# A change to a kernel

A Trainium2 kernel in raw Bass for eight cores. Each change is traced through the code before it is run; then its result is given, and at the end why.

## The inputs

From the reference program:

~~~python
D_MODEL = 1024
BATCH = 2
SEQ = 8192
DEPTH = 1
GRID_W = 64
CTX_LEN = 256
HEAD_DIM = 64
N_Q_HEADS = 8
N_KV_HEADS = 2
GQA_GROUP = N_Q_HEADS // N_KV_HEADS
WINDOW = 128
BLOCK = 128
ROPE_BASE = 10000.0
ROPE_PAIRS = HEAD_DIM // 4
N_GMLP_GROUPS = 8
GMLP_GROUP_DIM = 64
GMLP_WIDTH = N_GMLP_GROUPS * GMLP_GROUP_DIM
CHUNK = 128
FFN_HIDDEN = ((8 * D_MODEL // 3 + 255) // 256) * 256
Q_W = N_Q_HEADS * HEAD_DIM
KV_W = N_KV_HEADS * HEAD_DIM
IN_SPLITS = (Q_W, Q_W + KV_W, Q_W + 2 * KV_W, Q_W + 2 * KV_W + GMLP_WIDTH,
             Q_W + 2 * KV_W + 2 * GMLP_WIDTH, Q_W + 2 * KV_W + 2 * GMLP_WIDTH + D_MODEL)
IN_W = Q_W + 2 * KV_W + 2 * GMLP_WIDTH + 2 * D_MODEL
LN_EPS = 1e-5
NEG_INF = -1e30
DEEPNORM_ALPHA = (2 * DEPTH) ** 0.25
DEEPNORM_BETA = (8 * DEPTH) ** -0.25
kernel_name = 'hybrid_window_gqa_gmlp_dit_block'
def setup_inputs(seed: int = 0) -> dict:
    key = jax.random.key(seed)
    ks = jax.random.split(key, 21)
    f32 = jnp.float32
    def nrm(k, shape, s):
        return jax.random.normal(k, shape, f32) * s
    return {
        'x': nrm(ks[0], (BATCH, SEQ, D_MODEL), 1.0),
        'c': nrm(ks[1], (BATCH, D_MODEL), 1.0),
        'ctx': nrm(ks[2], (BATCH, CTX_LEN, D_MODEL), 1.0),
        'c_ctx': nrm(ks[3], (D_MODEL,), 1.0),
        'w_ada': nrm(ks[4], (DEPTH, D_MODEL, 6 * D_MODEL), 0.5 * D_MODEL ** -0.5),
        'b_ada': nrm(ks[5], (DEPTH, 6 * D_MODEL), 0.02),
        'w_in': nrm(ks[6], (DEPTH, D_MODEL, IN_W), D_MODEL ** -0.5),
        'attn_sink': nrm(ks[7], (DEPTH, N_Q_HEADS), 0.5),
        'gmlp_ln_g': 1.0 + nrm(ks[8], (DEPTH, GMLP_WIDTH), 0.02),
        'gmlp_ln_b': nrm(ks[9], (DEPTH, GMLP_WIDTH), 0.02),
        'w_spatial': nrm(ks[10], (DEPTH, N_GMLP_GROUPS, CHUNK, CHUNK), CHUNK ** -0.5),
        'b_spatial': 1.0 + nrm(ks[11], (DEPTH, N_GMLP_GROUPS, CHUNK), 0.02),
        'w_branch_a': nrm(ks[12], (DEPTH, Q_W, D_MODEL), Q_W ** -0.5),
        'w_branch_b': nrm(ks[13], (DEPTH, GMLP_WIDTH, D_MODEL), GMLP_WIDTH ** -0.5),
        'w_out': nrm(ks[14], (DEPTH, D_MODEL, D_MODEL), DEEPNORM_BETA * D_MODEL ** -0.5),
        'ln1_g': 1.0 + nrm(ks[15], (DEPTH, D_MODEL), 0.02),
        'ln1_b': nrm(ks[16], (DEPTH, D_MODEL), 0.02),
        'w_ffn_in': nrm(ks[17], (DEPTH, D_MODEL, 2 * FFN_HIDDEN), D_MODEL ** -0.5),
        'w_ffn_out': nrm(ks[18], (DEPTH, FFN_HIDDEN, D_MODEL), DEEPNORM_BETA * FFN_HIDDEN ** -0.5),
        'ln2_g': 1.0 + nrm(ks[19], (DEPTH, D_MODEL), 0.02),
        'ln2_b': nrm(ks[20], (DEPTH, D_MODEL), 0.02),
    }
~~~

## The kernel

This version passes the check below. Parts that the changes do not touch are left out, as marked.

~~~python
import numpy as np
from contextlib import ExitStack
import concourse.bass as bass
import concourse.mybir as mybir
from concourse.bass_utils import run_bass_kernel_spmd
F32 = mybir.dt.float32
BF16 = mybir.dt.bfloat16
AF = mybir.ActivationFunctionType
ALU = mybir.AluOpType
NCORES = 8
D = 1024
T = 2048
NT = 16
TH = 2304
NTH = 18
CTX = 256
FFH = 2816
NF = 22
FG = 2
NR = NF // FG
ALPHA = 2.0 ** 0.25
EPS = 1e-5
# ... lines 23 to 25 left out
class Sched:
# ... lines 27 to 32 left out
    def _resolve(self, eng, deps):
# ... lines 34 to 44 left out
        for (p, t) in flat:
            if self.waited[eng].get(p, 0) >= t:
                continue
            self.waited[eng][p] = t
            ws.append((p, t))
        return ws
    def op(self, eng, fn, deps=(), sig=True):
        ws = self._resolve(eng, deps)
        tick = None
        if sig:
            self.cnt[eng] += 1
            tick = (eng, self.cnt[eng])
        self.q[eng].append((ws, fn, eng if sig else None, 1))
        return tick
    def dma(self, eng, fn, key, deps=()):
        ws = self._resolve(eng, deps)
        self.dmacnt[key] = self.dmacnt.get(key, 0) + 16
        self.q[eng].append((ws, fn, 'dma:' + key, 16))
        return ('dma:' + key, self.dmacnt[key])
# ... lines 64 to 70 left out
    def emit(self, nc, es):
        sems = {}
        for e in self.ENG:
            sems[e] = es.enter_context(nc.semaphore("s_" + e))
        for k in self.dmacnt:
            sems['dma:' + k] = es.enter_context(nc.semaphore("d_" + k))
# ... lines 77 to 97 left out
    def alloc(self, dtype, shape, at=None):
        esz = 4 if dtype == F32 else 2
        n = int(np.prod(shape))
        nb = (n * esz + 63) // 64 * 64
        if at is None:
            off = self.top
            self.top += nb
        else:
            off = at
        assert off + nb <= self.nbytes, ("arena overflow", off, nb, self.nbytes)
        a = self.t[:, off // 2: off // 2 + n * esz // 2]
        if dtype == F32:
            a = a.bitcast(F32)
        if len(shape) == 2:
            a = a.rearrange('p (a b) -> p a b', a=shape[0])
        elif len(shape) == 3:
            a = a.rearrange('p (a b c) -> p a b c', a=shape[0], b=shape[1])
        return a, off, nb
def run_pipeline(stages, n_items, hook=None):
    K = len(stages)
    for it in range(n_items + K - 1):
# ... lines 119 to 124 left out
def build_nc(debug_stop=None):
    nc = bass.Bass("TRN2", target_bir_lowering=False)
    es = ExitStack()
    S = Sched()
    def din(name, shape):
        return nc.dram_tensor(name, list(shape), F32, kind="ExternalInput").ap()
# ... lines 131 to 142 left out
    bsbc_d = din("bsbc", [128, 512])
    wff1_d = din("wff1", [NR, 128, 8 * 512])
    wff2_d = din("wff2", [NR, 128, FG * 1024])
    ropec_d = din("ropec", [128, TH])
    ropes_d = din("ropes", [128, TH])
    masks_d = din("masks", [128, 4 * 128])
    ident_d = din("ident", [128, 128])
    perm_d = din("perm", [128, 128])
    esink_d = din("esink", [128, 8])
    glgc_d = din("glgc", [128, 4])
    glb_d = din("glb", [128, 512])
    ln1g_d = din("ln1g", [128, D])
    ln1b_d = din("ln1b", [128, D])
# ... lines 156 to 169 stand in the diff
    esink, _, _ = A.alloc(F32, [8])
    modc, _, _ = A.alloc(F32, [64])
    sc, _, _ = A.alloc(BF16, [16])
    neghalf, _, _ = A.alloc(F32, [32])
    bsbc, _, _ = A.alloc(F32, [512])
    glgc, _, _ = A.alloc(F32, [4])
    glbb, _, _ = A.alloc(BF16, [512])
    g2bc, _, _ = A.alloc(F32, [1024])
    stt, _, _ = A.alloc(F32, [8, 16])
    mvr, _, _ = A.alloc(F32, [8, 8])
    st_free = [None] * 8
    epst, _, _ = A.alloc(F32, [16])
    qraw1, _, _ = A.alloc(BF16, [512])
    CONST_END = A.top
    RA = A.top
    hT, _, nbA = A.alloc(BF16, [8, TH])
    RB = A.top
    RB_SIZE = 64 * 1024
    A.top = RB + RB_SIZE
    RC = A.top
    RC_SIZE = 36 * 1024
    A.top = RC + RC_SIZE
    RD = A.top
    RD_SIZE = 32 * 1024
    A.top = RD + RD_SIZE
    RE = A.top
# ... lines 196 to 198 left out
    qT, _, nb = A.alloc(BF16, [4, T], at=o); o += nb
    kT, _, nb = A.alloc(BF16, [TH], at=o); o += nb
    kcT, _, nb = A.alloc(BF16, [CTX], at=o); o += nb
    vaug, _, nb = A.alloc(BF16, [NTH, 2, 66], at=o); o += nb
    vcaug, _, nb = A.alloc(BF16, [2, 2, 66], at=o); o += nb
    guT, _, nb = A.alloc(BF16, [4, T], at=o); o += nb
    vn, _, nb = A.alloc(BF16, [NT, 512], at=o); o += nb
    RB_END = o
    assert o <= RB + RB_SIZE, (o - RB)
    xmid, _, _ = A.alloc(F32, [NT, D], at=RB)
    h2T, _, _ = A.alloc(BF16, [8, T], at=RA)
    hcT_off = None
    yaT, _, nb1 = A.alloc(BF16, [4, T], at=RC)
    ybT, _, nb2 = A.alloc(BF16, [4, T], at=RC + nb1)
    merged, _, _ = A.alloc(BF16, [8, T], at=RD)
    def sp_load(dst, src, key='const', deps=()):
        return S.dma('sp', lambda e, dst=dst, src=src: e.dma_start(out=dst, in_=src), key, deps)
    def pool_cast_load(dst, src, key, deps=()):
        return S.dma('pool', lambda e, dst=dst, src=src: e.dma_start(out=dst, in_=src, max_dma_last_dim=4096), key, deps)
    def flat(ap):
        return ap.rearrange('p a b -> p (a b)')
    def colpos(ti):
        return {0: 2048, NT + 1: 2176}.get(ti, (ti - 1) * 128)
    o = RC
    wqk, _, nb = A.alloc(BF16, [5, 8, 128], at=o); o += nb
    wu, _, nb = A.alloc(BF16, [4, 8, 128], at=o); o += nb
    wvvb, _, nb = A.alloc(BF16, [8, 640], at=o); o += nb
    hcT, _, nb = A.alloc(BF16, [8, CTX], at=o); o += nb
    scb, _, nb = A.alloc(BF16, [8, 128], at=o); o += nb
    bslice, _, nb = A.alloc(F32, [512], at=o); o += nb
# ... lines 229 to 232 left out
        w_, _, nb = A.alloc(BF16, [8, 512], at=o); o += nb
# ... lines 234 to 237 left out
        x_, _, nb = A.alloc(F32, [D], at=o); o += nb
        xin.append(x_)
    for i in range(2):
        x_, _, nb = A.alloc(BF16, [D], at=o); o += nb
        xnh.append(x_)
    for i in range(2):
        x_, _, nb = A.alloc(F32, [2, 512], at=o); o += nb
        ropet.append(x_)
    for i in range(2):
        x_, _, nb = A.alloc(F32, [512], at=o); o += nb
        rt1.append(x_)
    assert o <= RD + RD_SIZE, (o - RD)
    cvec_f, _, _ = A.alloc(F32, [16], at=RE)
    badac, _, _ = A.alloc(F32, [64], at=RE + 64)
    g1bc, _, nb = A.alloc(F32, [1024], at=RE + 384)
# ... lines 253 to 256 left out
        w_, _, nb = A.alloc(BF16, [8, 512], at=o); o += nb
        wring1.append(w_)
    for i in range(2):
        w_, _, nb = A.alloc(F32, [512], at=o); o += nb
        gvb.append(w_)
    for i in range(2):
        x_, _, nb = A.alloc(BF16, [D], at=o); o += nb
# ... lines 264 to 268 left out
        x_, _, nb = A.alloc(F32, [512], at=o); o += nb
        rt2.append(x_)
    q_, _, nb = A.alloc(BF16, [512], at=o); o += nb
# ... lines 272 to 283 left out
        src = xh if kindt == 'x' else ctxb
# ... lines 285 to 309 left out
    t_c = [sp_load(esink, esink_d), sp_load(bsbc, bsbc_d), sp_load(glgc, glgc_d)]
    t_cb = [pool_cast_load(flat(masks), masks_d, 'cb'), pool_cast_load(glbb, glb_d, 'cb')]
    T_CONST = [t_c[-1], t_cb[-1], t_m2]
# ... lines 313 to 319 left out
    fb_free = [None] * 8
    def mod_mm(blk, wb_, t_w, pm, t_bank):
        kind = colkind[blk]
        t_l = None
# ... lines 324 to 350 left out
        slot = dq['n_issued'] % 2
# ... lines 352 to 355 left out
        blk, slot, t_w = dq['issued'][dq['n_done']]
# ... lines 357 to 378 left out
        fb_free[bank] = t_e
# ... lines 380 to 385 left out
        st = stt[:, i]
        mv = mvr[:, i]
        S.op('dve', lambda e: e.bn_stats(out=st[:, 0:6], in_=xin[i][:, 0:512]), deps=[t_x[(g, i)], mv_free[i]], sig=False)
        t1 = S.op('dve', lambda e: e.bn_stats(out=st[:, 6:12], in_=xin[i][:, 512:1024]))
        ln[g]['ag'][i] = S.op('dve', lambda e: e.bn_aggr(out=mv[:, 0:2], in_=st[:, 0:12]), deps=[t1])
    def ln_rstd(g):
        t1 = S.op('pool', lambda e: e.tensor_scalar(out=mvr[:, 0:4, 4:5], in0=mvr[:, 0:4, 1:2], scalar1=EPS, scalar2=None,
                                                    op0=ALU.add), deps=ln[g]['ag'])
# ... lines 394 to 399 left out
        mv = mvr[:, i]
        t_n = S.op('act', lambda e, mv=mv: e.activation(out=xnh[i], in_=xin[i], func=AF.Identity, scale=mv[:, 2:3], bias=mv[:, 3:4]),
                   deps=[ln[g]['rs'], xnh_free[i]])
# ... lines 403 to 446 left out
    t_v = [None] * NTH
    t_vc = [None] * 2
# ... lines 449 to 454 left out
        b0 = (i % 2) * 2
# ... lines 456 to 465 left out
        kd, m, g, n_, b0, r, t_mm, t_raw = qk_open.pop(0)
# ... lines 467 to 475 left out
        fb_free[b0] = t_2
        fb_free[b0 + 1] = t_2
        rope_free[g % 2] = t_2
        dst = qT[:, m, g * 512:g * 512 + n_] if kd == 'q' else kT[:, g * 512:g * 512 + n_]
# ... lines 480 to 484 left out
        bank = 4 + cnt['u'] % 2; cnt['u'] += 1
# ... lines 486 to 490 left out
        t_e = S.op('act', lambda e, pq=pq, m=m, g=g: e.activation(
            out=guT[:, m, g * 512:(g + 1) * 512], in_=pq, func=AF.Gelu_apprx_tanh), deps=[t_mm])
        fb_free[bank] = t_e
# ... lines 494 to 504 left out
        t_e = S.op('act', lambda e, dstv=dstv, pv=pv: e.activation(
            out=dstv, in_=pv.rearrange('p (a b) -> p a b', a=2), func=AF.Copy), deps=[t_mm, t_vones, t_vcones])
        fb_free[bv] = t_e
# ... lines 508 to 522 left out
        fb_free[bvb] = t_ge
# ... lines 524 to 527 left out
        st = stt[:, 4 + r]; mv = mvr[:, 4 + r]
        t1 = S.op('dve', lambda e: e.bn_stats(out=st[:, 0:6], in_=gvb[r]), deps=[t_ge, st_free[4 + r]])
# ... lines 530 to 537 left out
        mv = mvr[:, 4 + r]
        t_n = S.op('dve', lambda e: e.tensor_scalar(out=vn[:, mt, :], in0=gvb[r], scalar1=mv[:, 0:1], scalar2=mv[:, 2:3],
                                                    op0=ALU.subtract, op1=ALU.mult), deps=[t_rs])
# ... lines 541 to 553 left out
        t_l = mod_mm(blk, wring0[blk], t_wada0[blk], pm_, None)
        t_e = mod_out(blk, pm_, t_l)
        fb_free[blk] = t_e
# ... lines 557 to 610 left out
    pq = bk((cnt['qk'] % 2) * 2)[:, 0:CTX]
    for k in range(8):
        t_mm = S.op('pe', lambda e, k=k, pq=pq: e.matmul(pq, lhsT=wqk[:, 4, k, :], rhs=hcT[:, k, :],
                                                         start=(k == 0), stop=(k == 7)),
                    deps=[fb_free[(cnt['qk'] % 2) * 2], t_hT[4]] if k == 0 else (), sig=(k == 7))
    t_kc = S.op('act', lambda e, pq=pq: e.activation(out=kcT, in_=pq, func=AF.Copy), deps=[t_mm])
# ... lines 617 to 619 left out
    assert dq['n_done'] == len(dq['blocks']) and not v_open and not qk_open
    t_modc = t_modc23
    t_g1 = [t_g[(0, 0)], t_g[(0, 1)]]
    t_g2 = [t_g[(1, 0)], t_g[(1, 1)]]
    def rstd_part(slot, deps):
        mv = mvr[:, slot]
        t4 = S.op('dve', lambda e: e.reciprocal(out=mv[:, 2:3], in_=mv[:, 4:5]), deps=[deps])
        t5 = S.op('dve', lambda e: e.scalar_tensor_tensor(out=mv[:, 3:4], in0=mv[:, 0:1], scalar=-1.0, in1=mv[:, 2:3],
                                                          op0=ALU.mult, op1=ALU.mult), deps=[t4])
        return mv[:, 0:1], mv[:, 2:3], mv[:, 3:4], t5
# ... lines 630 to 639 stand in the diff
        p_, _, nb = A.alloc(BF16, [512], at=o); o += nb
        yatm.append(p_)
    sbt = []
    for i in range(2):
        p_, _, nb = A.alloc(F32, [512], at=o); o += nb
        sbt.append(p_)
    dens, _, nb = A.alloc(F32, [2, 16], at=o); o += nb
    esk, _, nb = A.alloc(F32, [8], at=o); o += nb
    wab0, _, nb = A.alloc(BF16, [8, 128], at=o); o += nb
    assert o <= RD + RD_SIZE, (o - RD)
    wg0, _, _ = A.alloc(BF16, [16, 128], at=RC + 32 * 1024)
    wc1_pre = {}
    def issue_wc1_slot0():
        wc1_pre['t'] = [pool_cast_load(wab0.rearrange('p a b -> p (a b)'), wc1_d[0][:, 0:1024], 'wc1_0a'),
                        pool_cast_load(wg0.rearrange('p a b -> p (a b)'), wc1_d[0][:, 1024:3072], 'wc1_0b')]
    o = RE_FREE
    woutb, _, nb = A.alloc(BF16, [8, 1024], at=o); o += nb
    wstage = []
    for i in range(2):
        p_, _, nb = A.alloc(F32, [1024], at=o); o += nb
        wstage.append(p_)
    assert o <= ARENA_BYTES, (o, ARENA_BYTES)
    t_wst = pool_cast_load(wst.rearrange('p a b -> p (a b)'), wst_d, 'wst')
    t_esk = S.op('act', lambda e: e.activation(out=esk, in_=esink, func=AF.Exp), deps=[T_CONST])
    ws_free = [None, None]
    wo = {'t': None}
    def wout_step(k):
        r = k % 2
        t_l = S.dma('sp', lambda e, dst=wstage[r], k=k: e.dma_start(out=dst, in_=wout_d[:, k * 1024:(k + 1) * 1024]),
                    'wos%d' % r, deps=[ws_free[r]])
        wo['t'] = S.op('pool', lambda e, k=k, src=wstage[r]: e.tensor_tensor(out=woutb[:, k, :], in0=src, in1=g1bc, op=ALU.mult),
                       deps=[t_l] + t_g1)
        ws_free[r] = wo['t']
    fb_free = [None] * 8
    sbt_free = [None, None]
    t_yb = [None] * NT
    sc_st = {'i': 0}
    for g in range(8):
        t_b2 = S.op('pe', lambda e, g=g: e.matmul(
            bk(0)[(g % 2) * 64:(g % 2 + 1) * 64, (g // 2) * 128:(g // 2 + 1) * 128],
            lhsT=glbb[:, g * 64:(g + 1) * 64], rhs=wst[:, g, :], start=True, stop=True),
            deps=[t_wst, T_CONST] if g == 0 else (), sig=(g == 7))
# ... lines 682 to 688 stand in the diff
                g = 2 * c + gi
                outp = pf[gi * 64:(gi + 1) * 64, c * 128:(c + 1) * 128]
# ... lines 691 to 803 stand in the diff
        dbg['ybT'] = (ybT.rearrange('p a b -> p (a b)'), [128, 4 * T], BF16)
        return finish(nc, es, S, dbg, t_ya + t_yb + [t_wout])
    S.barrier()
    o = RB
    wc1 = []
    t_wc1 = [None] * 8
    for m in range(8):
        p_, _, nb = A.alloc(BF16, [24, 128], at=o); o += nb
        wc1.append(p_)
        if m == 0:
            t_wc1[m] = wc1_pre['t']
        else:
            t_wc1[m] = pool_cast_load(p_.rearrange('p a b -> p (a b)'), wc1_d[m], 'wc1_%d' % m)
    def wsel(m, idx):
# ... lines 818 to 824 stand in the diff
        sga.append(p_)
    mt1 = []
    for i in range(4):
        p_, _, nb = A.alloc(F32, [512], at=o); o += nb
        mt1.append(p_)
    assert o <= RB + RB_SIZE, (o - RB)
    fb_free = [None] * 8
    sga_free = [None] * 4
    mt_free = [None] * 4
# ... lines 834 to 843 stand in the diff
            bs_ = (ui % 2) * 4
            r2 = (ui % 2) * 2
            ui += 1
            pa, pb_, pga, pgb = bk(bs_), bk(bs_ + 1), bk(bs_ + 2), bk(bs_ + 3)
            tok = slice(tg * 512, (tg + 1) * 512)
            htok = tok
            for k in range(8):
                t_ga = S.op('pe', lambda e, k=k, pga=pga, wm=wm, m=m, htok=htok: e.matmul(
                    pga, lhsT=wsel(m, 8 + k), rhs=hT[:, k, htok], start=(k == 0), stop=(k == 7)),
                    deps=[t_w, fb_free[bs_ + 2]] if k == 0 else (), sig=(k == 7))
            for k in range(8):
                t_gb = S.op('pe', lambda e, k=k, pgb=pgb, wm=wm, m=m, htok=htok: e.matmul(
                    pgb, lhsT=wsel(m, 16 + k), rhs=hT[:, k, htok], start=(k == 0), stop=(k == 7)),
                    deps=[fb_free[bs_ + 3]] if k == 0 else (), sig=(k == 7))
            for k in range(4):
                t_a = S.op('pe', lambda e, k=k, pa=pa, wm=wm, m=m, tok=tok: e.matmul(
                    pa, lhsT=wsel(m, k), rhs=yaT[:, k, tok], start=(k == 0), stop=(k == 3)),
                    deps=[fb_free[bs_]] if k == 0 else (), sig=(k == 3))
            for k in range(4):
                t_b = S.op('pe', lambda e, k=k, pb_=pb_, wm=wm, m=m, tok=tok: e.matmul(
# ... lines 864 to 867 left out
            t_sb = S.op('act', lambda e, dst=sga[r2 + 1], pgb=pgb: e.activation(out=dst, in_=pgb, func=AF.Sigmoid),
# ... lines 869 to 891 left out
    for i in range(NXR2):
        x_, _, nb = A.alloc(F32, [D], at=o); o += nb
        xr.append(x_)
    wk = []
    for i in range(NWK):
        x_, _, nb = A.alloc(F32, [D], at=o); o += nb
        wk.append(x_)
    xnb = []
    for i in range(2):
        x_, _, nb = A.alloc(BF16, [D], at=o); o += nb
        xnb.append(x_)
    assert o <= RC + 28 * 1024, (o - RC)
    NWR = 3
    w1 = [None] * NWR
    w2 = [None] * NWR
    w1[0], _, _ = A.alloc(BF16, [8, 512], at=RC + 28 * 1024)
    c2pre = {}
    ln1g, ln1b = wstage[0], wstage[1]
    fb_free = [None] * 8
    xr_free = [None] * NXR2
    wk_free = [None] * NWK
# ... lines 913 to 918 stand in the diff
        c2[t]['x'] = S.dma('sp', lambda e, dst=xr[r], t=t: e.dma_start(out=dst, in_=xh[(t + 1) * 128:(t + 2) * 128, :]),
                           'xr%d' % r, deps=[xr_free[r]])
        b0 = (t % 2) * 2
        c2[t]['mm'] = []
        for half in range(2):
            pm_ = bk(b0 + half)
            for k in range(8):
                t_mm = S.op('pe', lambda e, k=k, pm_=pm_, t=t, half=half: e.matmul(
                    pm_, lhsT=merged[:, k, t * 128:(t + 1) * 128], rhs=woutb[:, k, half * 512:(half + 1) * 512],
                    start=(k == 0), stop=(k == 7)),
                    deps=[t_wout, fb_free[b0 + half]] + [t_merged[(kk, t // 4)] for kk in range(8)] if k == 0 else (),
                    sig=(k == 7))
            c2[t]['mm'].append(t_mm)
    def c2_s1(t):
        r = t % NXR2
        w = wk[t % NWK]
        b0 = (t % 2) * 2
        for half in range(2):
            pm_ = bk(b0 + half)
# ... lines 938 to 943 left out
        sl = t % 4
        st = stt[:, sl]; mv = mvr[:, sl]
        S.op('dve', lambda e: e.bn_stats(out=st[:, 0:6], in_=w[:, 0:512]), deps=[t_pre, st_free[sl]], sig=False)
        t1 = S.op('dve', lambda e: e.bn_stats(out=st[:, 6:12], in_=w[:, 512:1024]))
        c2[t]['ag1'] = S.op('dve', lambda e: e.bn_aggr(out=mv[:, 0:2], in_=st[:, 0:12]), deps=[t1])
    def c2_s2(t):
        mv = mvr[:, t % 4]
        c2[t]['sq1'] = S.op('act', lambda e: e.activation(out=mv[:, 4:5], in_=mv[:, 1:2], func=AF.Sqrt, bias=epst[:, 0:1],
                                                          scale=1.0), deps=[c2[t]['ag1'], t_m3])
    def c2_s3(t):
        _, _, _, c2[t]['r1'] = rstd_part(t % 4, [c2[t]['sq1']])
    def c2_s4(t):
        mv = mvr[:, t % 4]
        w = wk[t % NWK]
        c2[t]['n1'] = S.op('act', lambda e: e.activation(out=w, in_=w, func=AF.Identity, scale=mv[:, 2:3], bias=mv[:, 3:4]),
                           deps=[c2[t]['r1']])
        st_free[t % 4] = c2[t]['n1']
    def c2_s5(t):
        w = wk[t % NWK]
        t_g_ = S.op('pool', lambda e: e.tensor_tensor(out=xmid[:, t, :], in0=w, in1=ln1g, op=ALU.mult),
                    deps=[c2[t]['n1'], c2pre['ln1']])
        wk_free[t % NWK] = t_g_
# ... lines 966 to 972 stand in the diff
        src = xmid[:, t, :]
        S.op('dve', lambda e: e.bn_stats(out=st[:, 0:6], in_=src[:, 0:512]), deps=[t_xmid[t], st_free[sl]], sig=False)
        t1 = S.op('dve', lambda e: e.bn_stats(out=st[:, 6:12], in_=src[:, 512:1024]))
        c2[t]['ag2'] = S.op('dve', lambda e: e.bn_aggr(out=mv[:, 0:2], in_=st[:, 0:12]), deps=[t1])
    def c2_s7(t):
        mv = mvr[:, 4 + t % 4]
        c2[t]['sq2'] = S.op('act', lambda e: e.activation(out=mv[:, 4:5], in_=mv[:, 1:2], func=AF.Sqrt, bias=epst[:, 0:1],
                                                          scale=1.0), deps=[c2[t]['ag2']])
    def c2_s8(t):
        _, _, _, c2[t]['r2'] = rstd_part(4 + t % 4, [c2[t]['sq2']])
    def c2_s9(t):
        mv = mvr[:, 4 + t % 4]
        r = t % 2
        c2[t]['n2'] = S.op('act', lambda e: e.activation(out=xnb[r], in_=xmid[:, t, :], func=AF.Identity,
                                                         scale=mv[:, 2:3], bias=mv[:, 3:4]), deps=[c2[t]['r2'], xnb_free[r]])
        st_free[4 + t % 4] = c2[t]['n2']
    def c2_s10(t):
        r = t % 2
        ptA = bkb(4 + 2 * r)
        ptB = bkb(5 + 2 * r)
        for c in range(8):
            pt = ptA if c < 4 else ptB
# ... lines 995 to 1001 left out
    def c2_s11(t):
# ... lines 1003 to 1005 left out
        for c in range(8):
            dst = h2T[:, c, t * 128:(t + 1) * 128]
            pt = ptA if c < 4 else ptB
            t_ev = S.op('act', lambda e, c=c, dst=dst, pt=pt: e.activation(
                out=dst, in_=pt[:, (c % 4) * 128:(c % 4 + 1) * 128], func=AF.Identity,
                scale=mcol(3, c, 0), bias=mcol(2, c, 0)),
                deps=[c2[t]['trA'], c2[t]['trB'], t_modc23] if c == 0 else (), sig=(c == 3 or c == 7))
# ... lines 1013 to 1018 left out
    def c2_hook(it):
        if it == 1:
            c2pre['ln1'] = [sp_load(ln1g, ln1g_d, 'ln1'), sp_load(ln1b, ln1b_d, 'ln1')][-1]
        if it == 3:
            c2pre['w1'] = pool_cast_load(w1[0].rearrange('p a b -> p (a b)'), wff1_d[0], 'wf1_0')
    run_pipeline([c2_s0, c2_s1, c2_s2, c2_s3, c2_s4, c2_s5, c2_s5w, c2_s6, c2_s7, c2_s8, c2_s9, c2_s10, c2_s11], NT,
                 hook=c2_hook)
    if debug_stop == 'C2':
        dbg['xmid'] = (xmid.rearrange('p a b -> p (a b)'), [128, NT * D], F32)
# ... lines 1028 to 1090 stand in the diff
        tok = slice(tg * 512, (tg + 1) * 512)
        for k in range(8):
            t_g_ = S.op('pe', lambda e, k=k, pg=pg, slot=slot, fi=fi, tok=tok: e.matmul(
                pg, lhsT=w1[slot][:, k, fi * 128:(fi + 1) * 128], rhs=h2T[:, k, tok], start=(k == 0), stop=(k == 7)),
                deps=[t_w1[r], fb_free[b0]] if k == 0 else (), sig=(k == 7))
        for k in range(8):
# ... lines 1097 to 1223 stand in the diff
    dbg_ticks = []
    for name, spec in dbg.items():
        ap, shape = spec[0], spec[1]
        dt_ = spec[2] if len(spec) > 2 else F32
        d = nc.dram_tensor("dbg_" + name, list(shape), dt_, kind="ExternalOutput").ap()
        dbg_ticks.append(S.dma('sp', lambda e, d=d, ap=ap: e.dma_start(out=d, in_=ap), 'dbg', deps=final_ticks))
    S.barrier()
    S.emit(nc, es)
    es.close()
    return nc
def _rope_tables(start):
    pos = np.concatenate([np.arange(start, start + T), np.arange(start - 128, start), np.arange(start + T, start + T + 128)])
# ... lines 1236 to 1240 left out
    for d in range(64):
        p_ = rows if d < 32 else cols
# ... lines 1243 to 1286 left out
        cs = slice(m * 128, (m + 1) * 128)
# ... lines 1288 to 1294 left out
    bsbc = np.zeros((128, 4, 128), np.float32)
# ... lines 1296 to 1298 left out
    bsbc = bsbc.reshape(128, 512)
# ... lines 1300 to 1308 left out
        for fi in range(FG):
# ... lines 1310 to 1328 left out
    for core in range(NCORES):
# ... lines 1330 to 1342 left out
        m.update(xh=xhalo, ctxb=np.ascontiguousarray(ctx[b]), cvec=cv, ropec=rc, ropes=rs, masks=np.ascontiguousarray(mk))
# ... lines 1344 to 1353 left out
    for core in range(NCORES):
# ... lines 1355 to 1358 left out
~~~

## The check

Each version is built for the chip and then run in the instruction-level simulator with its race detector on. The run must end, and the outputs must be finite and agree with the reference within bounds. A version can fail by a data race, a semaphore race, a deadlock, NaN or inf, wrong values, a read of memory that it has not written, or a refusal by the build. The simulator fills memory that was never written with NaN and refuses most reads of bytes that still belong to an earlier tile.

## Change 1, to the kernel above

~~~diff
--- before.py
+++ after.py
@@ -156,14 +156,17 @@
     ln2g_d = din("ln2g", [128, D])
     ln2b_d = din("ln2b", [128, D])
     out_d = nc.dram_tensor("out", [T, D], F32, kind="ExternalOutput").ap()
+    xmid_d = nc.dram_tensor("xmid_d", [T, D], F32).ap()
     dbg = {}
     ARENA_BYTES = 212736
     A = Arena(nc, es, ARENA_BYTES)
-    banks = [es.enter_context(nc.psum_tensor("bank%d" % i, [128, 512], F32)) for i in range(8)]
+    bank = es.enter_context(nc.psum_tensor("bank", [128, 8 * 512], F32))
     def bk(i):
-        return banks[i][:, :]
+        return bank[:, i * 512:(i + 1) * 512]
+    def bk2(i):
+        return bank[:, i * 512:(i + 2) * 512]
     def bkb(i):
-        return banks[i][:, :].bitcast(BF16)
+        return bk(i).bitcast(BF16)
     ident, _, _ = A.alloc(BF16, [128])
     perm, _, _ = A.alloc(BF16, [128])
     masks, _, _ = A.alloc(BF16, [4, 128])
@@ -630,10 +633,10 @@
     S.barrier()
     o = RD
     wst, _, nb = A.alloc(BF16, [8, 128], at=o); o += nb
-    NPT = 20
+    NPT = 10
     PT = []
     for i in range(NPT):
-        p_, _, nb = A.alloc(BF16, [4, 128], at=o); o += nb
+        p_, _, nb = A.alloc(BF16, [8, 128], at=o); o += nb
         PT.append(p_)
     yatm = []
     for i in range(2):
@@ -682,7 +685,7 @@
     t_bs2 = S.op('dve', lambda e: e.tensor_tensor(out=bsbc, in0=bk(0), in1=bsbc, op=ALU.add), deps=[t_b2, T_CONST])
     fb_free[0] = t_bs2
     def gmlp_tile(t):
-        b0 = sc_st['i'] % 4; sc_st['i'] += 1
+        b0 = 6 + t % 2
         pf = bk(b0)
         for c in range(4):
             for gi in range(2):
@@ -691,113 +694,133 @@
                 t_mm = S.op('pe', lambda e, outp=outp, g=g, t=t: e.matmul(
                     outp, lhsT=vn[:, t, g * 64:(g + 1) * 64], rhs=wst[:, g, :], start=True, stop=True),
                     deps=[t_wst, fb_free[b0], t_vn[t]] if (c == 0 and gi == 0) else (), sig=(c == 3 and gi == 1))
+        gm[t] = t_mm
+    def gmlp_out(t):
+        b0 = 6 + t % 2
         r = t % 2
         for c in range(4):
             cs = slice(c * 128, (c + 1) * 128)
-            t_sb = S.op('dve', lambda e, pf=pf, dst=sbt[r], c=c, cs=cs: e.scalar_tensor_tensor(
+            t_sb = S.op('dve', lambda e, pf=bk(b0), dst=sbt[r], c=c, cs=cs: e.scalar_tensor_tensor(
                 out=dst[:, cs], in0=pf[:, cs], scalar=glgc[:, c:c + 1], in1=bsbc[:, cs], op0=ALU.mult, op1=ALU.add),
-                deps=[t_mm, t_bs2, sbt_free[r]])
+                deps=[gm[t], t_bs2, sbt_free[r]])
         fb_free[b0] = t_sb
-        t_yb[t] = S.op('dve', lambda e, src=sbt[r], t=t: e.tensor_tensor(
+        t_yb[t] = S.op('pool', lambda e, src=sbt[r], t=t: e.tensor_tensor(
             out=ybT[:, :, t * 128:(t + 1) * 128], in0=src.rearrange('p (a b) -> p a b', a=4),
             in1=guT[:, :, t * 128:(t + 1) * 128], op=ALU.mult), deps=[t_sb])
         sbt_free[r] = t_yb[t]
     pt_free = [None] * NPT
     yatm_free = [None, None]
-    o_free = [None] * 4
+    o_free = [None, None]
+    s_free = [None, None]
     t_ya = [None] * NT
-    att = [dict() for _ in range(NT)]
+    gm = [None] * NT
+    att = [dict(p={}) for _ in range(NT)]
     def att_srcs(j):
         srcs = []
         for s in range(3):
             kt = j + s
-            srcs.append((kT[:, colpos(kt):colpos(kt) + 128], vaug[:, kt], [t_v[kt]]))
+            srcs.append((kT[:, colpos(kt):colpos(kt) + 128], vaug[:, kt], t_v[kt]))
         for s in range(2):
-            srcs.append((kcT[:, s * 128:(s + 1) * 128], vcaug[:, s], [t_vc[s]]))
+            srcs.append((kcT[:, s * 128:(s + 1) * 128], vcaug[:, s], t_vc[s]))
         return srcs
-    def att_front(j):
-        base = (j % 2) * 10
+    def att_scores(j, s):
+        slot = (j % 2) * 5 + s
+        ksrc = att_srcs(j)[s][0]
+        i2 = sc_st['i'] % 2; sc_st['i'] += 1
+        for kv in range(2):
+            t_mm = S.op('pe', lambda e, psb=bk(2 * i2 + kv), ksrc=ksrc, kv=kv, j=j: e.matmul(
+                psb, lhsT=ksrc[kv * 64:(kv + 1) * 64, :], rhs=qT[kv * 64:(kv + 1) * 64, :, j * 128:(j + 1) * 128],
+                start=True, stop=True), deps=[s_free[i2]] if kv == 0 else (), sig=(kv == 1))
+        t_e = S.op('act', lambda e, pt=PT[slot], psb=bk2(2 * i2): e.activation(
+            out=pt.rearrange('p a b -> p (a b)'), in_=psb, func=AF.Exp, scale=0.125),
+            deps=[t_mm, pt_free[slot]])
+        s_free[i2] = t_e
+        att[j]['p'][s] = t_e
+    def att_mask(j, s):
+        slot = (j % 2) * 5 + s
+        mi = (0 if j == 0 else 1) if s == 0 else (3 if j == NT - 1 else 2)
+        att[j]['p'][s] = S.op('dve', lambda e, pt=PT[slot], mi=mi: e.tensor_tensor(
+            out=pt, in0=pt, in1=masks[:, mi:mi + 1, :].to_broadcast([128, 8, 128]), op=ALU.mult),
+            deps=[att[j]['p'][s], T_CONST])
+    def att_pv(j, kv, gs):
+        base = (j % 2) * 5
         srcs = att_srcs(j)
-        t_p = {}
-        att[j]['p'] = t_p
-        for s, (ksrc, vsrc, vdep) in enumerate(srcs):
-            for kv in range(2):
-                bi = sc_st['i'] % 4; sc_st['i'] += 1
-                psb = bk(bi)
-                pt = PT[base + s * 2 + kv]
-                t_mm = S.op('pe', lambda e, psb=psb, ksrc=ksrc, kv=kv, j=j: e.matmul(
-                    psb, lhsT=ksrc[kv * 64:(kv + 1) * 64, :], rhs=qT[kv * 64:(kv + 1) * 64, :, j * 128:(j + 1) * 128],
-                    start=True, stop=True), deps=[fb_free[bi]])
-                t_e = S.op('act', lambda e, pt=pt, psb=psb: e.activation(
-                    out=pt.rearrange('p a b -> p (a b)'), in_=psb, func=AF.Exp, scale=0.125),
-                    deps=[t_mm, pt_free[base + s * 2 + kv]])
-                fb_free[bi] = t_e
-                if s == 0 or s == 2:
-                    mi = (0 if j == 0 else 1) if s == 0 else (3 if j == NT - 1 else 2)
-                    t_e = S.op('pool', lambda e, pt=pt, mi=mi: e.tensor_tensor(
-                        out=pt, in0=pt, in1=masks[:, mi:mi + 1, :].to_broadcast([128, 4, 128]), op=ALU.mult),
-                        deps=[t_e, T_CONST])
-                t_p[(s, kv)] = t_e
-    def att_back(j):
-        base = (j % 2) * 10
-        srcs = att_srcs(j)
-        t_p = att[j]['p']
-        t_o = [None, None]
-        for kv in range(2):
-            ob = bk(4 + 2 * (j % 2) + kv).rearrange('p (a b) -> p a b', a=4)
-            for g in range(4):
-                for s, (ksrc, vsrc, vdep) in enumerate(srcs):
-                    pt = PT[base + s * 2 + kv]
-                    t_mm = S.op('pe', lambda e, ob=ob, g=g, pt=pt, vsrc=vsrc, kv=kv, s=s: e.matmul(
-                        ob[:, g, 0:65], lhsT=pt[:, g, :], rhs=vsrc[:, kv, 0:65], start=(s == 0), stop=(s == 4)),
-                        deps=[t_p[(s, kv)], o_free[2 * (j % 2) + kv]] + vdep, sig=(g == 3 and s == 4))
-            t_o[kv] = t_mm
-        for s in range(5):
-            for kv in range(2):
-                pt_free[base + s * 2 + kv] = t_o[kv]
+        ob = bk(4 + kv).rearrange('p (a b) -> p a b', a=4)
+        order = (1, 0, 2, 3, 4)
+        for g in gs:
+            for i, s in enumerate(order):
+                t_mm = S.op('pe', lambda e, ob=ob, g=g, pt=PT[base + s], vsrc=srcs[s][1], kv=kv, i=i: e.matmul(
+                    ob[:, g, 0:65], lhsT=pt[:, kv * 4 + g, :], rhs=vsrc[:, kv, 0:65], start=(i == 0), stop=(i == 4)),
+                    deps=[att[j]['p'][s], o_free[kv], srcs[s][2]], sig=(g == 3 and i == 4))
+        if gs[-1] == 3:
+            att[j][('o', kv)] = t_mm
+            if kv == 1:
+                for s in range(5):
+                    pt_free[base + s] = t_mm
+    def att_norm(j, kv):
         r = j % 2
         dn = dens[:, r]
         ya = yatm[r].rearrange('p (k g d) -> p k g d', k=2, g=4)
-        t_n = None
-        for kv in range(2):
-            ob = bk(4 + 2 * (j % 2) + kv).rearrange('p (a b) -> p a b', a=4)
-            t_a = S.op('dve', lambda e, ob=ob, dn=dn, kv=kv: e.tensor_tensor(
-                out=dn[:, kv * 4:(kv + 1) * 4], in0=ob[:, :, 64], in1=esk[:, kv * 4:(kv + 1) * 4], op=ALU.add),
-                deps=[t_o[kv], t_esk, yatm_free[r]])
-            t_b = S.op('dve', lambda e, dn=dn, kv=kv: e.reciprocal(out=dn[:, 8 + kv * 4:8 + (kv + 1) * 4],
-                                                                  in_=dn[:, kv * 4:(kv + 1) * 4]), deps=[t_a])
-            t_n = S.op('dve', lambda e, ob=ob, dn=dn, kv=kv, ya=ya: e.tensor_tensor(
-                out=ya[:, kv], in0=ob[:, :, 0:64],
-                in1=dn[:, 8 + kv * 4:8 + (kv + 1) * 4].unsqueeze(2).to_broadcast([128, 4, 64]), op=ALU.mult),
-                deps=[t_b])
-            o_free[2 * (j % 2) + kv] = t_n
-        att[j]['n'] = t_n
-    def att_tail(j):
+        ob = bk(4 + kv).rearrange('p (a b) -> p a b', a=4)
+        t_a = S.op('dve', lambda e, ob=ob, dn=dn, kv=kv: e.tensor_tensor(
+            out=dn[:, kv * 4:(kv + 1) * 4], in0=ob[:, :, 64], in1=esk[:, kv * 4:(kv + 1) * 4], op=ALU.add),
+            deps=[att[j][('o', kv)], t_esk, yatm_free[r]])
+        t_b = S.op('dve', lambda e, dn=dn, kv=kv: e.reciprocal(out=dn[:, 8 + kv * 4:8 + (kv + 1) * 4],
+                                                              in_=dn[:, kv * 4:(kv + 1) * 4]), deps=[t_a])
+        att[j]['n'] = S.op('dve', lambda e, ob=ob, dn=dn, kv=kv, ya=ya: e.tensor_tensor(
+            out=ya[:, kv], in0=ob[:, :, 0:64],
+            in1=dn[:, 8 + kv * 4:8 + (kv + 1) * 4].unsqueeze(2).to_broadcast([128, 4, 64]), op=ALU.mult),
+            deps=[t_b])
+        o_free[kv] = att[j]['n']
+    def att_turn(j):
         r = j % 2
-        t_n = att[j]['n']
-        ptb = bkb(4 + 2 * (j % 2))
+        b0 = 6 + (j + 1) % 2
+        ptb = bkb(b0)
         for c in range(4):
             t_tr = S.op('pe', lambda e, c=c, ptb=ptb, src=yatm[r]: e.transpose(
                 ptb[:, c * 128:(c + 1) * 128], src[:, c * 128:(c + 1) * 128], ident),
-                deps=[t_n] if c == 0 else (), sig=(c == 3))
+                deps=[att[j]['n'], fb_free[b0]] if c == 0 else (), sig=(c == 3))
         yatm_free[r] = t_tr
         t_ya[j] = S.op('dve', lambda e, ptb=ptb, j=j: e.tensor_copy(
             out=yaT[:, :, j * 128:(j + 1) * 128], in_=ptb[:, 0:512].rearrange('p (a b) -> p a b', a=4)),
             deps=[t_tr])
-        o_free[2 * (j % 2)] = t_ya[j]
-    att_front(0)
-    for j in range(NT + 1):
-        if j + 1 < NT:
-            att_front(j + 1)
-        if j < NT:
+        fb_free[b0] = t_ya[j]
+    for j in range(-1, NT + 1):
+        nxt = j + 1 < NT
+        cur = 0 <= j < NT
+        if nxt:
+            att_scores(j + 1, 0)
+        if cur:
             gmlp_tile(j)
-            att_back(j)
+        if nxt:
+            att_mask(j + 1, 0)
+            att_scores(j + 1, 1)
+        if cur:
+            gmlp_out(j)
+            att_pv(j, 0, (0, 1))
+        if nxt:
+            att_scores(j + 1, 2)
+        if cur:
+            att_pv(j, 0, (2, 3))
+        if nxt:
+            att_mask(j + 1, 2)
+        if cur:
+            att_norm(j, 0)
+        if 0 <= j - 1:
+            att_turn(j - 1)
+        if nxt:
+            att_scores(j + 1, 3)
+        if cur:
+            att_pv(j, 1, (0, 1))
+        if nxt:
+            att_scores(j + 1, 4)
+        if cur:
+            att_pv(j, 1, (2, 3))
+            att_norm(j, 1)
             if 2 <= j < 10:
                 wout_step(j - 2)
             if j == 10:
                 issue_wc1_slot0()
-        if j >= 1:
-            att_tail(j - 1)
     t_wout = wo['t']
     if debug_stop == 'B':
         dbg['yaT'] = (yaT.rearrange('p a b -> p (a b)'), [128, 4 * T], BF16)
@@ -818,7 +841,6 @@
         if m == 0:
             return wab0[:, idx, :] if idx < 8 else wg0[:, idx - 8, :]
         return wc1[m][:, idx, :]
-    outpre = {}
     sga = []
     for i in range(4):
         p_, _, nb = A.alloc(F32, [512], at=o); o += nb
@@ -834,10 +856,6 @@
     t_merged = {}
     ui = 0
     for m in range(8):
-        if m == 4:
-            for t_ in range(NT):
-                outpre['t'] = S.dma('sp', lambda e, t_=t_: e.dma_start(out=out_d[t_ * 128:(t_ + 1) * 128, :], in_=ln2b_d),
-                                    'outpre', deps=[t_wc1[7]])
         wm = wc1[m]
         t_w = t_wc1[m]
         for tg in range(4):
@@ -913,6 +931,7 @@
     xnb_free = [None, None]
     t_h2 = [None] * NT
     t_xmid = [None] * NT
+    t_spill = [None] * NT
     c2 = [dict() for _ in range(NT)]
     def c2_s0(t):
         r = t % NXR2
@@ -966,7 +985,8 @@
         t_xmid[t] = S.dma('pool', lambda e: e.dma_start(out=xmid[:, t, :], in_=ln1b, accum_op=ALU.add), 'xb%d' % t,
                           deps=[t_g_, c2pre['ln1']])
     def c2_s5w(t):
-        pass
+        t_spill[t] = S.dma('sp', lambda e, t=t: e.dma_start(out=xmid_d[t * 128:(t + 1) * 128, :], in_=xmid[:, t, :]),
+                           'spill%d' % (t % 4), deps=[t_xmid[t], t_spill[t - 4] if t >= 4 else None])
     def c2_s6(t):
         sl = 4 + t % 4
         st = stt[:, sl]; mv = mvr[:, sl]
@@ -1028,63 +1048,38 @@
         dbg['h2T'] = (h2T.rearrange('p a b -> p (a b)'), [128, 8 * T], BF16)
         return finish(nc, es, S, dbg, t_h2 + t_xmid)
     S.barrier()
-    o = RC
+    act, _, _ = A.alloc(BF16, [NF, T], at=RB)
+    w2, _, _ = A.alloc(BF16, [NF, 1024], at=RD)
+    assert RB + NF * T * 2 <= RC + 28 * 1024 and RD + NF * 2048 <= RE + 12 * 1024 + 64
+    o = RE + 12 * 1024 + 64
     for i in range(1, NWR):
         w1[i], _, nb = A.alloc(BF16, [8, 512], at=o); o += nb
-    for i in range(NWR):
-        w2[i], _, nb = A.alloc(BF16, [FG, 1024], at=o); o += nb
-    assert o <= RC + 28 * 1024, (o - RC)
-    o = RD
-    actb = []
-    for i in range(2):
-        p_, _, nb = A.alloc(BF16, [FG, T], at=o); o += nb
-        actb.append(p_)
-    w2st = []
-    for i in range(2):
-        p_, _, nb = A.alloc(F32, [FG, 1024], at=o); o += nb
-        w2st.append(p_)
-    assert o <= RD + RD_SIZE, (o - RD)
-    o = RE + 64
     sgb = []
+    o = RC + 24 * 1024
     for i in range(2):
         p_, _, nb = A.alloc(F32, [512], at=o); o += nb
         sgb.append(p_)
-    ln2g, _, nb = A.alloc(F32, [D], at=o); o += nb
-    ln2b, _, nb = A.alloc(F32, [D], at=o); o += nb
-    y0 = []
-    for i in range(3):
-        p_, _, nb = A.alloc(F32, [D], at=o); o += nb
-        y0.append(p_)
-    assert o <= ARENA_BYTES, (o, ARENA_BYTES)
-    t_ln2 = [sp_load(ln2g, ln2g_d, 'ln2'), sp_load(ln2b, ln2b_d, 'ln2')][-1]
+    assert o <= RC + 28 * 1024
     w_free = [None] * NWR
-    w2st_free = [None, None]
     t_w1 = [None] * NR
     t_w2 = [None] * NR
-    def load_round(r):
+    def load_w1(r):
         slot = r % NWR
         if r == 0:
             t_w1[r] = c2pre['w1']
         else:
             t_w1[r] = pool_cast_load(w1[slot].rearrange('p a b -> p (a b)'), wff1_d[r], 'wf1_%d' % slot, deps=[w_free[slot]])
-        s2 = r % 2
-        t_l = S.dma('sp', lambda e, dst=w2st[s2], r=r: e.dma_start(out=dst.rearrange('p a b -> p (a b)'), in_=wff2_d[r]),
-                    'wf2_%d' % s2, deps=[w2st_free[s2]])
-        t_w2[r] = S.op('pool', lambda e, slot=slot, s2=s2: e.tensor_tensor(
-            out=w2[slot], in0=w2st[s2], in1=g2bc.unsqueeze(1).to_broadcast([128, FG, 1024]), op=ALU.mult),
-            deps=[t_l, w_free[slot]] + t_g2)
-        w2st_free[s2] = t_w2[r]
+    def load_w2(r):
+        t_w2[r] = pool_cast_load(w2[:, r * FG:(r + 1) * FG, :].rearrange('p a b -> p (a b)'), wff2_d[r], 'wf2_%d' % r)
     fb_free = [None] * 8
     sg_free = [None, None]
-    act_free = [None, None]
     t_act = {}
-    t_acc = [None] * NT
     gu_i = 0
     def emit_gu_unit(r, tg, fi):
         nonlocal gu_i
         slot = r % NWR
-        ab = actb[r % 2]
-        b0 = (gu_i % 2) * 2
+        f = r * FG + fi
+        b0 = (gu_i % 4) * 2
         s_ = gu_i % 2
         gu_i += 1
         pg, pu = bk(b0), bk(b0 + 1)
@@ -1097,127 +1092,109 @@
             t_u_ = S.op('pe', lambda e, k=k, pu=pu, slot=slot, fi=fi, tok=tok: e.matmul(
                 pu, lhsT=w1[slot][:, k, 256 + fi * 128:256 + (fi + 1) * 128], rhs=h2T[:, k, tok],
                 start=(k == 0), stop=(k == 7)), deps=[fb_free[b0 + 1]] if k == 0 else (), sig=(k == 7))
+        w_free[slot] = t_u_
         t_s = S.op('act', lambda e, dst=sgb[s_], pg=pg: e.activation(out=dst, in_=pg, func=AF.Silu),
                    deps=[t_g_, sg_free[s_]])
         fb_free[b0] = t_s
-        t_m = S.op('dve', lambda e, ab=ab, fi=fi, tok=tok, pu=pu, sg=sgb[s_]: e.tensor_tensor(
-            out=ab[:, fi, tok], in0=pu, in1=sg, op=ALU.mult), deps=[t_u_, t_s, act_free[r % 2]])
+        t_m = S.op('dve', lambda e, f=f, tok=tok, pu=pu, sg=sgb[s_]: e.tensor_tensor(
+            out=act[:, f, tok], in0=pu, in1=sg, op=ALU.mult), deps=[t_u_, t_s])
         fb_free[b0 + 1] = t_m
         sg_free[s_] = t_m
-        t_act[(r, fi, tg)] = t_m
-    def emit_gu_tg(r, tg):
-        for fi in range(FG):
-            emit_gu_unit(r, tg, fi)
-    def emit_gu(r):
+        t_act[(f, tg)] = t_m
+    for r in range(min(NWR, NR)):
+        load_w1(r)
+        load_w2(r)
+    for r in range(NR):
         for tg in range(4):
-            emit_gu_tg(r, tg)
-    def emit_dn_tile(rounds, t):
-        b0 = 4 + (t % 2) * 2
-        last_mm = None
+            for fi in range(FG):
+                emit_gu_unit(r, tg, fi)
+        if r + NWR < NR:
+            load_w1(r + NWR)
+            load_w2(r + NWR)
+    t_gu_end = [w_free[(NR - 1) % NWR]]
+    o = RA
+    NXM, NY = 3, 3
+    xm = []
+    for i in range(NXM):
+        p_, _, nb = A.alloc(F32, [D], at=o); o += nb
+        xm.append(p_)
+    y0 = []
+    for i in range(NY):
+        p_, _, nb = A.alloc(F32, [D], at=o); o += nb
+        y0.append(p_)
+    ln2g, _, nb = A.alloc(F32, [D], at=o); o += nb
+    ln2b, _, nb = A.alloc(F32, [D], at=o); o += nb
+    assert o <= RB, (o, RB)
+    t_ln2 = [S.dma('sp', lambda e: e.dma_start(out=ln2g, in_=ln2g_d), 'ln2', deps=t_gu_end),
+             S.dma('sp', lambda e: e.dma_start(out=ln2b, in_=ln2b_d), 'ln2')][-1]
+    xm_free = [None] * NXM
+    y_free = [None] * NY
+    t_out = []
+    tl = [dict() for _ in range(NT)]
+    def xm_load(t):
+        r3 = t % NXM
+        tl[t]['x'] = S.dma('sp', lambda e, t=t, r3=r3: e.dma_start(out=xm[r3], in_=xmid_d[t * 128:(t + 1) * 128, :]),
+                           'xm%d' % r3, deps=[t_gu_end, t_spill[t], xm_free[r3]])
+    def dn_mm(t):
+        b0 = (t % 4) * 2
+        tl[t]['mm'] = []
         for half in range(2):
             pd = bk(b0 + half)
-            n_mm = len(rounds) * FG
-            i_mm = 0
-            for r in rounds:
-                slot = r % NWR
-                ab = actb[r % 2]
-                for fi in range(FG):
-                    t_mm = S.op('pe', lambda e, pd=pd, fi=fi, t=t, half=half, ab=ab, slot=slot, i_mm=i_mm, n_mm=n_mm: e.matmul(
-                        pd, lhsT=ab[:, fi, t * 128:(t + 1) * 128], rhs=w2[slot][:, fi, half * 512:(half + 1) * 512],
-                        start=(i_mm == 0), stop=(i_mm == n_mm - 1)),
-                        deps=[t_w2[r], fb_free[b0 + half], t_act[(r, fi, t // 4)]], sig=(i_mm == n_mm - 1))
-                    i_mm += 1
-            accv = xmid[:, t, half * 512:(half + 1) * 512]
-            if rounds[0] == 0:
-                t_ad = S.op('dve', lambda e, accv=accv, pd=pd: e.scalar_tensor_tensor(
-                    out=accv, in0=accv, scalar=ALPHA, in1=pd, op0=ALU.mult, op1=ALU.add), deps=[t_mm, t_acc[t]])
-            else:
-                t_ad = S.op('dve', lambda e, accv=accv, pd=pd: e.tensor_tensor(
-                    out=accv, in0=pd, in1=accv, op=ALU.add), deps=[t_mm, t_acc[t]])
-            fb_free[b0 + half] = t_ad
-            t_acc[t] = t_ad
-            last_mm = t_mm
-        return last_mm
-    def emit_dn(r):
-        last_mm = None
-        for t in range(NT):
-            last_mm = emit_dn_tile([r], t)
-        act_free[r % 2] = last_mm
-        w_free[r % NWR] = last_mm
-    y_free = [None] * 3
-    t_out = []
-    tl = [dict() for _ in range(NT)]
-    def tail_s1(t):
+            for f in range(NF):
+                t_mm = S.op('pe', lambda e, pd=pd, f=f, t=t, half=half: e.matmul(
+                    pd, lhsT=act[:, f, t * 128:(t + 1) * 128], rhs=w2[:, f, half * 512:(half + 1) * 512],
+                    start=(f == 0), stop=(f == NF - 1)),
+                    deps=([fb_free[b0 + half]] if f == 0 else []) + [t_w2[f // FG], t_act[(f, t // 4)]], sig=(f == NF - 1))
+            tl[t]['mm'].append(t_mm)
+    def dn_evac(t):
+        b0 = (t % 4) * 2
+        r3 = t % NXM
+        y = y0[t % NY]
         sl = t % 4
-        st = stt[:, sl]; mv = mvr[:, sl]
-        src = xmid[:, t, :]
-        S.op('dve', lambda e: e.bn_stats(out=st[:, 0:6], in_=src[:, 0:512]), deps=[t_acc[t], st_free[sl]], sig=False)
-        t1 = S.op('dve', lambda e: e.bn_stats(out=st[:, 6:12], in_=src[:, 512:1024]))
-        tl[t]['ag'] = S.op('dve', lambda e: e.bn_aggr(out=mv[:, 0:2], in_=st[:, 0:12]), deps=[t1])
-    def tail_s2(t):
-        mv = mvr[:, t % 4]
-        tl[t]['sq'] = S.op('act', lambda e: e.activation(out=mv[:, 4:5], in_=mv[:, 1:2], func=AF.Sqrt, bias=epst[:, 0:1],
-                                                         scale=1.0), deps=[tl[t]['ag']])
-    def tail_s3(t):
-        _, _, _, tl[t]['r'] = rstd_part(t % 4, [tl[t]['sq']])
-    def tail_s4(t):
-        mv = mvr[:, t % 4]
-        r3 = t % 3
-        tl[t]['n'] = S.op('act', lambda e: e.activation(out=y0[r3], in_=xmid[:, t, :], func=AF.Identity,
-                                                        scale=mv[:, 2:3], bias=mv[:, 3:4]), deps=[tl[t]['r'], y_free[r3]])
-        st_free[t % 4] = tl[t]['n']
-    def tail_s5(t):
-        r3 = t % 3
-        tl[t]['g'] = S.op('pool', lambda e: e.tensor_tensor(out=y0[r3], in0=y0[r3], in1=ln2g, op=ALU.mult),
-                          deps=[tl[t]['n'], t_ln2])
-    def tail_s6(t):
-        r3 = t % 3
-        t_st_ = S.dma('pool', lambda e, t=t: e.dma_start(out=out_d[t * 128:(t + 1) * 128, :], in_=y0[r3], accum_op=ALU.add),
-                      'out%d' % r3, deps=[tl[t]['g'], outpre['t']])
-        y_free[r3] = t_st_
-        t_out.append(t_st_)
-    tail_stages = [tail_s1, tail_s2, tail_s3, tail_s4, tail_s5, tail_s6]
-    tail_state = {'n': 0}
-    def tail_step(t_new):
-        it = tail_state['n']; tail_state['n'] += 1
-        K = len(tail_stages)
-        for k in reversed(range(K)):
-            i = it - k
-            if 0 <= i < NT and (t_new is not None or True):
-                if i <= (t_new if t_new is not None else NT - 1):
-                    tail_stages[k](i)
-    for r in range(min(NWR, NR)):
-        load_round(r)
-    R1, R2 = NR - 2, NR - 1
-    emit_gu(0)
-    for r in range(NR - 2):
-        if r + 1 < NR - 2:
-            gu_units = [(tg, fi) for tg in range(4) for fi in range(FG)]
-            per = NT // len(gu_units)
-            last_mm = None
-            for i_, (tg, fi) in enumerate(gu_units):
-                emit_gu_unit(r + 1, tg, fi)
-                for t in range(i_ * per, (i_ + 1) * per):
-                    last_mm = emit_dn_tile([r], t)
-            act_free[r % 2] = last_mm
-            w_free[r % NWR] = last_mm
-        else:
-            emit_gu_tg(R1, 0)
-            emit_dn(r)
-        if r + NWR < NR:
-            load_round(r + NWR)
-    emit_gu_tg(R2, 0)
-    order = [('GU', 1), ('DN', 0), ('GU', 2), ('DN', 1), ('GU', 3), ('DN', 2), ('DN', 3)]
-    for kind_, tg in order:
-        if kind_ == 'GU':
-            emit_gu_tg(R1, tg)
-            emit_gu_tg(R2, tg)
-        else:
-            for t in range(4 * tg, 4 * tg + 4):
-                emit_dn_tile([R1, R2], t)
-                tail_step(t)
-    for _ in range(len(tail_stages)):
-        tail_step(None)
+        st = stt[:, sl]
+        for half in range(2):
+            hs = slice(half * 512, (half + 1) * 512)
+            t_a = S.op('dve', lambda e, hs=hs, pd=bk(b0 + half), y=y: e.tensor_tensor(
+                out=y[:, hs], in0=pd, in1=g2bc[:, hs], op=ALU.mult), deps=[tl[t]['mm'][half], t_g2, y_free[t % NY]])
+            fb_free[b0 + half] = t_a
+            t_b = S.op('dve', lambda e, hs=hs, x=xm[r3], y=y: e.scalar_tensor_tensor(
+                out=y[:, hs], in0=x[:, hs], scalar=ALPHA, in1=y[:, hs], op0=ALU.mult, op1=ALU.add),
+                deps=[t_a, tl[t]['x']])
+            t_c = S.op('dve', lambda e, hs=hs, y=y, half=half, st=st: e.bn_stats(
+                out=st[:, half * 6:(half + 1) * 6], in_=y[:, hs]), deps=[t_b, st_free[sl]])
+        xm_free[r3] = t_b
+        mv = mvr[:, sl]
+        t_ag = S.op('dve', lambda e, mv=mv, st=st: e.bn_aggr(out=mv[:, 0:2], in_=st[:, 0:12]), deps=[t_c])
+        tl[t]['sq'] = S.op('act', lambda e, mv=mv: e.activation(out=mv[:, 4:5], in_=mv[:, 1:2], func=AF.Sqrt,
+                                                                bias=epst[:, 0:1], scale=1.0), deps=[t_ag])
+    def dn_norm(t):
+        y = y0[t % NY]
+        _, rstd, nmr, t_r = rstd_part(t % 4, [tl[t]['sq']])
+        t_n = S.op('act', lambda e, y=y, rstd=rstd, nmr=nmr: e.activation(
+            out=y, in_=y, func=AF.Identity, scale=rstd, bias=nmr), deps=[t_r])
+        st_free[t % 4] = t_n
+        last = t == NT - 1
+        for half in range(2):
+            hs = slice(half * 512, (half + 1) * 512)
+            eng = 'dve' if (last and half == 0) else 'pool'
+            t_gm = S.op(eng, lambda e, y=y, hs=hs: e.tensor_tensor(out=y[:, hs], in0=y[:, hs], in1=ln2g[:, hs], op=ALU.mult),
+                        deps=[t_n, t_ln2])
+            tl[t][half] = S.op(eng, lambda e, y=y, hs=hs: e.tensor_tensor(out=y[:, hs], in0=y[:, hs], in1=ln2b[:, hs], op=ALU.add),
+                               deps=[t_gm, t_ln2])
+        t_st = S.dma('sp', lambda e, t=t, y=y: e.dma_start(out=out_d[t * 128:(t + 1) * 128, :], in_=y),
+                     'out%d' % (t % NY), deps=[tl[t][0], tl[t][1]])
+        y_free[t % NY] = t_st
+        t_out.append(t_st)
+    for t in range(min(NXM, NT)):
+        xm_load(t)
+    for t in range(NT):
+        dn_mm(t)
+        if t >= 1:
+            dn_norm(t - 1)
+        dn_evac(t)
+        if t >= 1 and t - 1 + NXM < NT:
+            xm_load(t - 1 + NXM)
+    dn_norm(NT - 1)
     assert len(t_out) == NT
     return finish(nc, es, S, dbg, t_out)
 def finish(nc, es, S, dbg, final_ticks):
~~~

### Trace

1. Hunks in order.
- DRAM scratch `xmid_d` is added. Eight PSUM tensors become one `bank` of [128, 4096] F32; `bk` slices it and `bk2` spans two banks.
- `NPT` goes from 20 to 10, with tiles of [8,128] BF16.
- gMLP moves to banks 6 and 7 and is split into `gmlp_tile` and `gmlp_out`; the ybT multiply moves to pool.
- Attention is rewritten. Scores use banks 0-3 under a new `s_free`, PV uses banks 4 and 5 under a two-entry `o_free`, and the transpose uses banks 6 and 7.
- `outpre` and its DMAs are removed.
- `t_spill` is added, and `c2_s5w` stores xmid through keys `spill0..3`.
- The FFN is rewritten: full `act` at RB, full `w2` at RD, `w1` ring, `sgb`, then a down pass with `xm`, `y0`, `ln2g`, `ln2b` at RA.

2. PSUM size and operands. 4096 x 4 = 16384 bytes per partition is exactly eight 2 KiB banks, and `bk(i)` starts at i x 2048 bytes. Each score matmul writes 512 fp32, one bank. The Exp reads 1024 fp32 over two banks, and the Trainium skill allows one instruction to read several PSUM banks. Its output is SBUF BF16 [8,128], also 1024 elements. These operands are legal.

3. PT space. Before, 20 x 1024 = 20480 bytes; now, 10 x 2048 = 20480. The RD total is unchanged.

4. Who used banks 0-3 before the first score? The printed code before the loop has eight matmuls into `bk(0)[(g % 2) * 64:...]`, the last of which signals `t_b2`. Then DVE runs `out=bsbc, in0=bk(0), in1=bsbc`, deps `[t_b2, T_CONST]`, giving `t_bs2`. That read covers all 128 partitions and 512 columns of bank 0. The release is recorded as `fb_free[0] = t_bs2`.

5. Does the first score matmul consult that release? The loop begins at j = -1: `nxt` is true and `cur` is false, so the first call is `att_scores(0, 0)`. `sc_st['i']` is 0, since `gmlp_tile` no longer advances it and has not run, so i2 = 0. For kv = 0 the target is `bk(0)`, with `deps=[s_free[i2]]`. `s_free = [None, None]`, so the list resolves to no wait. The old code had `deps=[fb_free[bi]]` with bi = 0, which was `t_bs2`.

6. Could another edge order the pair? Between the `t_b2` matmuls and this score matmul the PE queue holds nothing else: the diff context from `t_bs2` through the function definitions to the loop has no barrier and no PE op. PE therefore proceeds from the last bias matmul directly to a matmul that overwrites all of bank 0. DVE starts its read only after `t_b2` completes, which is just when PE is free to write. The barrier before phase B precedes both. The later `s_free[0] = t_e` covers only the ACT read, and nothing in that chain waits on `t_bs2`. `gmlp_out` waits on it, but on DVE and much later. The pair is PE write against DVE read, in the same bank and all quadrants, with no order. The Trainium skill's PSUM page says such an overlap raises a collision and may return wrong data.

7. Other banks in the loop. At j = 0, `gmlp_tile(0)` takes bank 6 and `gmlp_out(0)` sets `fb_free[6]`. At j = 1, `gmlp_tile(1)` takes bank 7, then `att_turn(0)` takes 6 + 1 = 7 and waits on `fb_free[7]`, the gMLP evacuation. At j = 16 only `att_turn(15)` runs, on bank 6, and it waits on the release left by `att_turn(13)`, which used bank 6 at j = 14. Banks 6 and 7 are ordered.

8. PV groups. Groups g = 0..3 share bank 4 + kv, each running start to stop before the next begins, in disjoint 65-column ranges. A start clears bits only, and earlier groups are finished, so their sums stand. `o_free[kv]` is the final normalise, which comes after the denominator read. PT slots (j%2)x5+s are released by the last kv = 1 matmul, and PE order puts the kv = 0 reads before it. Masks for s = 0 and s = 2 are emitted before the PV reads that take their updated tick. These accesses are ordered.

9. The spill. `t_spill[t]` waits on `t_xmid[t]`; tile 4 reuses key `spill0` after waiting on `t_spill[0]`. `xm_load(t)` waits on `t_spill[t]` before it reads DRAM. The `act` writes over xmid rely on `S.barrier()` to include DMA counts, and its body is left out.

10. FFN space. CONST_END = 11136, so RB = 48000, RC = 113536, RD = 150400, RE = 183168.
- `act` takes 22 x 4096 = 90112 bytes and ends at 138112, exactly where `sgb` begins; `sgb` ends at 142208, where `w1[0]` begins.
- `w2` takes 45056 bytes and ends at 195456, below 195520.
- `w1[1]` and `w1[2]` end at 211904, below 212736.
- The RA tiles take 8 x 4096 = 32768 of 36864 bytes. Everything fits.

11. FFN order. In round 0 the units use bank pairs 0, 2, 4, 6, then 0 again, each with its release. `load_w1(3)` reuses slot 0 after the last `t_u_` of round 0. After round 10, `t_gu_end` is slot 1's last matmul, and it guards the DMAs over h2T. The first `y` write waits on a later PE tick. `g2bc` is applied at evacuation instead of in the weights, which is the same product. `y_free` and `xm_free` guard ring reuse at t = 3. The removed `outpre` preload goes together with its wait, and `ln2b` is now added on chip.

12. Deadlock. Every dependency is a tick already emitted, and queues follow emission order, so no cycle can form.

13. Weighing. The one fault found is the lost handover of bank 0: `fb_free[0] = t_bs2` is written, but `att_scores` looks at `s_free[0]`, which is None. It is met at the first score matmul of phase B, with no ordering on any schedule. Wrong bias values could follow, but the unordered access comes first. The forecast is a data race on PSUM bank 0 between the DVE read making `bsbc` and the PE write of tile 0's scores.

Verdict before the run: it fails with a data race (chance of passing: 4 in 100).

### Result

The version failed with a data race.

~~~text
PsumBankConflict: PSUM bank conflict (core 0): DVE READ(bank) and the earlier PE WRITE(bank) both use PSUM bank 0, partitions 0-31, and nothing orders them: the earlier instruction is PE instruction #1070 and engine DVE is only synchronized with PE instructions through #1069.
Prior Instruction I-1245 :  PE Matmult out=[dt.float32@bank_set:[[4096, 128], [1, 512]]] in=[dt.bfloat16@arena_set+24000:[[106368, 64], [2048, 4], [1, 128]], dt.bfloat16@arena_set+34240:[[106368, 64], [1, 128]]] start_tensor_calc=True stop_tensor_calc=True tile_size=(64, 128) tile_position=(0, 0) 
Current Instruction I-7755 : DVE TensorTensor out=[dt.float32@arena_set+512:[[53184, 128], [1, 512]]] in=[dt.float32@bank_set:[[4096, 128], [1, 512]], dt.float32@arena_set+512:[[53184, 128], [1, 512]]] op=AluOpType.add  update:S[s_dve]++1
~~~

## Trying a fix

Steps 4 to 6 found it. PE #1070 is the first score matmul (qT at arena 24000, kT at 34240); DVE I-7755 makes `bsbc` and is synchronized only through #1069, the bias matmuls. `s_free[0]` must start with `t_bs2`; no other score bank has an unreleased reader.

~~~diff
--- before.py
+++ after.py
@@ -712,5 +712,5 @@
     yatm_free = [None, None]
     o_free = [None, None]
-    s_free = [None, None]
+    s_free = [t_bs2, None]
     t_ya = [None] * NT
     gm = [None] * NT
~~~

The first score matmul then waits for the DVE read of bank 0, and later ones inherit that order through the Exp releases. DVE needs only `t_b2` and the constants, all emitted earlier, so no cycle forms, and no space changes. The remaining risk is a second fault hidden behind this one, most likely in the spill or the overlaid FFN buffers; the printed waits and space totals there hold, so a pass is likely. Chance of passing: 85 in 100.

The patched version passed the check.

The pass confirms that the missing wait was the fault and that no second one lay behind it in the simulator; the patched version was not run on a chip. The patch cures the fault. It holds the first score matmul, which writes bank 0, until the DVE read of that bank is done. The PE instructions queued behind it wait too, although those that write other banks had no conflict with that read. Adding `t_bs2` to the deps of the kv = 0 score matmul would also do.

## Why change 1 failed

The rule is that two engines on one PSUM bank and quadrant need an order. It is in the message and on the Trainium skill's PSUM page, which also says that an overlap raises `PSUM_COLLISION` and that colliding reads mostly return wrong data.

On a chip, a late read could also put scores into `bsbc`, so it is exposed too (not run).

Before the change, `att_front(0)` waited on `fb_free[bi]` with bi = 0, which held `t_bs2`.

The trace in hindsight. The forecast of a data race was right. Steps 4 to 6 decided it, and they hold. The layout figures recount: RB = 48000 bytes agrees with the element offset 24000 in the message, `act` ends at 138112, and `w1` ends at 211904.

Step 9 rested on the left-out body of `S.barrier()`. The pass of the patched version, which differs only in the first entry of `s_free`, settles that doubt and bears out steps 7 to 12 as far as the simulator goes.

To carry over. When a change gives one user of a PSUM bank a new release list, find every earlier user of that bank on another engine and check that something orders it before the first new access: its release in the list which that access waits on, a barrier, or a chain of other waits. A one-time setup use before the loop is easily left behind in the old list.
